# A change to a kernel

A Trainium2 kernel in raw Bass. Each change is traced through the code before it is run; then its result is given, and at the end why.

## The inputs

From the reference program:

~~~python
D_MODEL = 1024
BATCH = 1
SEQ = 256
DEPTH = 1
CHUNK = 64
HEAD_DIM = 64
N_HEADS_SB = 4
N_HEADS_CH = 8
CONV_CH = 256
CONV_WIDTH = 3
N_PREV_CHUNKS = 8
BAND = (N_PREV_CHUNKS + 1) * CHUNK
REL_CLIP = 128
Q_BLOCK = 128
D_SB = N_HEADS_SB * HEAD_DIM
D_CH = N_HEADS_CH * HEAD_DIM
D_MIX = D_SB + D_CH + CONV_CH
D_IN = 3 * D_SB + 3 * D_CH + 3 * CONV_CH
N_OUT_GROUPS = D_MIX // HEAD_DIM
D_FF = ((8 * D_MODEL // 3 + 255) // 256) * 256
EPS = 1e-6
GMLP_WIDTH = 768
GMLP_GROUPS = 4
GMLP_GROUP_DIM = GMLP_WIDTH // GMLP_GROUPS
GMLP_CHUNK = 128
HEADS_PER_GROUP = 4
DILATED_GROUPS = ((128, 1), (512, 4), (2048, 16))
N_ATTN_GROUPS = 3
N_ATTN_HEADS = N_ATTN_GROUPS * HEADS_PER_GROUP
ATTN_WIDTH = N_ATTN_HEADS * HEAD_DIM
ATTN_OUT_WIDTH = HEADS_PER_GROUP * HEAD_DIM
ATTN_BLOCK = 128
ROPE_THETA = 500000.0
ROT_DIM = HEAD_DIM // 4
N_BRANCHES = 2
IN_WIDTH = 2 * GMLP_WIDTH + 3 * ATTN_WIDTH + N_BRANCHES * D_MODEL
D_FF_2 = 2816
_drawn_inputs = setup_inputs
def setup_inputs(seed=0):
    out = dict(first_inputs(seed))
    for name, value in second_inputs(seed + 1).items():
        if name != "x":
            out[name + "_2"] = value
    return out
def setup_inputs(seed=0):
    import zlib
    import numpy as np
    out = dict(_drawn_inputs(seed))
    spreads = {}
    factors = {'q_norm_w': 4.219,
     'k_norm_w': 5.337,
     'out_norm_w': 3.388,
     'ffn_norm_w': 4.665,
     'mix_norm_g_2': 7.198,
     'gmlp_norm_g_2': 27.676,
     'ffn_norm_g_2': 16.537,
     'conv_b_2': 47.222,
     'final_norm_g_2': 8.111,
     'b_spatial_2': 3.419}
    for name, (base, spread) in spreads.items():
        noise = np.random.default_rng([zlib.crc32(name.encode()), seed]).standard_normal(out[name].shape)
        drawn = base * np.exp(spread * noise) if base else spread * noise
        out[name] = __import__('jax').numpy.asarray(drawn.astype(out[name].dtype))
    for name, factor in factors.items():
        out[name] = (out[name] * factor).astype(out[name].dtype)
    return out
~~~

## The kernel

This version passes the check below. Parts that the changes do not touch are left out, as marked.

~~~python
import concourse.bass as bass
from concourse import mybir
import numpy as np
F32 = mybir.dt.float32
F32R = mybir.dt.float32r
I32 = mybir.dt.int32
ALU = mybir.AluOpType
ACT = mybir.ActivationFunctionType
AX = mybir.AxisListType
D = 1024
FF = 2816
NF = FF // 128
KT = D // 128
EPS = 1e-6
BIG = 1.0e30
HOLD = 4
WARM = 10
UNIT = 1024
GROUPS_1 = [(0, 512), (512, 256), (768, 512), (1280, 512), (1792, 512)]
CONV_COLS = [2560, 2816, 2688, 2944, 2304, 2432]
GROUPS_2 = [(1536, 512), (2048, 256), (2304, 512), (2816, 256), (3072, 512), (3584, 256),
            (768, 512), (1280, 256)]
GATES_AHEAD = 2
GATE_COLS = 3840
V_AN, V_ON, V_QK, V_CW, V_GG, V_C2, V_CB, V_N = 0, 8, 16, 18, 24, 30, 96, 118
MAGIC = 1.5 * 2.0 ** 23
TWO_PI = 6.283185307179586
TP_HI = round(TWO_PI * 1024) / 1024
TP_LO = TWO_PI - TP_HI
PI_32 = 3.1415925
INV_FREQ = [1.0, 0.1939227432012558, 0.03760603070259094, 0.007292664609849453, 0.0014142135623842478,
            0.00027424818836152554, 5.3182957344688475e-05, 1.0313385246263351e-05]
TURNS = {8: -1.6105975943630455, 16: 2.3772461169130457, 24: -0.8939688666801969}
def split_angle(v):
    hi = round(TURNS[v] * 1024) / 1024
    return hi, TURNS[v] - hi
def ffn_steps():
    steps = [("up", 0)]
    for f in range(NF):
        steps.append(("gu" if f >= 4 else "g", f))
        if 0 <= f - 2 < NF - HOLD:
            steps.append(("dn", f - 2))
    return steps + [("dn", f) for f in range(NF - HOLD, NF)]
def merge_steps():
    steps = [("gate", d) for d in range(GATES_AHEAD)]
    for d in range(KT):
        if d + GATES_AHEAD < KT:
            steps.append(("gate", d + GATES_AHEAD))
        steps.append(("br", d))
        if 0 <= d - HOLD:
            steps.append(("out", d - HOLD))
    return steps + [("out", d) for d in range(KT - HOLD, KT)]
def weight_units():
    units = []
    def tiles(name, c0):
        units.append([(name, k, c0, 128) for k in range(KT)])
    def groups(name, cols):
        for c0, w in cols:
            per = UNIT // w
            for k in range(0, KT, per):
                units.append([(name, k + i, c0, w) for i in range(per)])
    def ffn(gate, up, up0, down):
        for what, f in ffn_steps():
            if what == "up":
                groups(up, [(up0, 512)])
            elif what == "dn":
                units.append([(down, f, 0, D)])
            else:
                tiles(gate, f * 128)
                if what == "gu":
                    tiles(up, up0 + f * 128)
# ... lines 72 to 91 left out
class Queue:
    def __init__(self, sem):
        self.sem, self.count, self.ops, self.seen = sem, 0, [], {}
    def wait(self, *tokens):
        for sem, value in tokens:
            if self.seen.get(sem.name, 0) < value:
                self.seen[sem.name] = value
                self.ops.append((None, sem, value))
    def __call__(self, fn, *tokens, inc=True):
        self.wait(*tokens)
        self.ops.append([fn, inc])
        if inc:
            self.count += 1
            return (self.sem, self.count)
    def mark(self):
        if not self.ops[-1][1]:
            self.ops[-1][1] = True
            self.count += 1
        return (self.sem, self.count)
    def dma(self, sem, value, fn, *tokens):
        self.wait(*tokens)
        self.ops.append((fn, sem))
        return (sem, value)
    def play(self, eng):
        for op in self.ops:
            if op[0] is None:
                eng.wait_ge(op[1], op[2])
            elif op[1] is True:
                op[0](eng).then_inc(self.sem, 1)
            elif op[1] is False:
                op[0](eng)
            else:
                op[0](eng).then_inc(op[1], 16)
def two_block_program(nc, T, out):
    units = weight_units()
    NU = len(units)
    NR, NH, LA = 4, 7, 5
    def at(off, name, shape, dt=F32):
        return nc.alloc_sbuf_tensor_at(name, shape, dt, offset=off)
    class Arena:
        def __init__(self, lo, hi=229360):
            self.lo, self.hi = lo, hi
        def __call__(self, name, shape, dt=F32):
            off, n = self.lo, 4
            for s in shape[1:]:
                n *= s
            self.lo = off + (n + 31) // 32 * 32
            assert self.lo <= self.hi, (name, self.lo, self.hi)
            return at(off, name, shape, dt)
    M = Arena(16512)
# ... lines 142 to 145 left out
    xa_at = M.lo
    xa_h = M("xa_h", [128, KT, 256], F32R)
    xa_l = M("xa_l", [128, KT, 256], F32R)
    xb_at = M.lo
    xb_h = M("xb_h", [128, KT, 256], F32R)
# ... lines 151 to 168 left out
    pb = [nc.alloc_psum_tensor(f"bank{i}", [128, 512], F32) for i in range(8)]
    def semaphore(name):
        return nc.alloc_semaphore(f"s_{name}")
    sraw = [semaphore(f"raw{i}") for i in range(NR)]
    P, A, V, G = [Queue(semaphore(n)) for n in ("pe", "act", "dve", "pool")]
    S = Queue(None)
    def mm(o, l, r, start, stop, *w, inc=False):
        return P(lambda e: e.matmul(o, l, r, start=start, stop=stop), *w, inc=inc)
    def mm3(o, lh, ll, rh, rl, first, last, *w):
        mm(o, lh, rh, first, False, *w)
        mm(o, lh, rl, False, False)
        mm(o, ll, rh, False, last)
    def tr(o, i):
        P(lambda e: e.transpose(o, i, ident[:, :]), id_tok, inc=False)
    def act(o, i, f, *w, **kw):
        return A(lambda e: e.activation(o, i, f, **kw), *w)
    def copy(o, i, *w, **kw):
        return act(o, i, ACT.Copy, *w, **kw)
    def vcopy(o, i, *w):
        return V(lambda e: e.tensor_copy(o, i), *w)
    def tt(q, o, a, b, op, *w):
        return q(lambda e: e.tensor_tensor(out=o, in0=a, in1=b, op=op), *w)
    def ts(q, o, a, s1, s2, op0, op1, *w):
        if op1 is None:
            return q(lambda e: e.tensor_scalar(o, a, s1, None, op0=op0), *w)
        return q(lambda e: e.tensor_scalar(o, a, s1, s2, op0=op0, op1=op1), *w)
    def stt(o, a, s, b, op0, op1, *w):
        return V(lambda e: e.scalar_tensor_tensor(out=o, in0=a, scalar=s, in1=b, op0=op0, op1=op1), *w)
    def rsum(o, i, *w):
        return V(lambda e: e.tensor_reduce(o, i, AX.X, ALU.add), *w)
    def low(o, src, hi, *w):
        return tt(V, o, src, hi.bitcast(F32), ALU.subtract, *w)
    def low_gain(o, src, gain, hi, *w):
        return stt(o, src, gain, hi.bitcast(F32), ALU.mult, ALU.subtract, *w)
    def memset(o, v, *w):
        return G(lambda e: e.memset(o, v), *w)
    def select(o, pattern, op, fill, base, cm, *w):
        return G(lambda e: e.affine_select(out=o, in_=o, compare_op=op, fill=fill, base=base,
                                           pattern=pattern, channel_multiplier=cm), *w)
    def inv_sqrt(o, i, n, *w):
        return tt(G, o, i, half[:, 0:n], ALU.pow, half_tok, *w)
    def flat(ap):
        return ap.rearrange("p a b -> p (a b)")
    def by64(ap):
        return ap.rearrange("p (g d) -> p g d", d=64)
    def over64(ap):
        return ap.unsqueeze(2).broadcast_to([128, ap.shape[1], 64])
    weights = {"split": 0, "load": 0, "unit": 0, "hold": False}
    raw_tok, whi_tok, wlo_tok, wfree = {}, {}, {}, {}
    loads = [0] * NR
    def load_to(c):
        while weights["load"] <= min(c, NU // 2 - 1):
            n = weights["load"]
            slot = raw[n % NR]
            split_before = [wlo_tok[2 * (n - NR) + 1]] if n >= NR else []
            loads[n % NR] += 1
            tok = S.dma(sraw[n % NR], 16 * loads[n % NR],
                        lambda e, n=n, slot=slot: e.dma_start(slot[:, :], T["w"][n]), *split_before)
            raw_tok[2 * n], raw_tok[2 * n + 1] = tok, tok
            weights["load"] += 1
    def load_halves(u):
        c = u // 2
        for i in range(2):
            o = slice(u % 2 * UNIT + i * 512, u % 2 * UNIT + i * 512 + 512)
            raw_tok[u, i] = S.dma(semaphore(f"first{u}{i}"), 16,
                                  lambda e, o=o: e.dma_start(raw[c][:, o], T["w"][c][:, o]))
        weights["load"] = c + 1
    def load_unit(u):
        c, o = u // 2, slice(u % 2 * UNIT, u % 2 * UNIT + UNIT)
        raw_tok[u] = S.dma(semaphore(f"first{u}"), 16, lambda e: e.dma_start(raw[c][:, o], T["w"][c][:, o]))
        weights["load"] = c + 1
    def split_half(u, i):
        o = slice(i * 512, i * 512 + 512)
        src = raw[u // 2][:, u % 2 * UNIT + i * 512:u % 2 * UNIT + i * 512 + 512]
        h, l = whi[u][:, o], wlo[u][:, o]
        whi_tok[u, i] = copy(h, src, raw_tok[u, i])
        wlo_tok[u, i] = wlo_tok[u] = low(l, src, h, whi_tok[u, i])
        weights["split"] = u + 1
    def split_to(u):
        while weights["split"] <= min(u, NU - 1) and not weights["hold"]:
            n = weights["split"]
            if n >= NH and n - NH not in wfree:
                return
            c = n // 2
# ... lines 253 to 260 left out
    def next_units(n):
        weights["unit"] += n
        return list(range(weights["unit"] - n, weights["unit"]))
    def unit(u):
        split_to(u + LA)
        P.wait(wlo_tok[u])
        return whi[u % NH], wlo[u % NH]
    def release(u):
        wfree[u] = P.mark()
        return wfree[u]
    bank_free = {i: [] for i in range(8)}
    def token_unit(u, ts_, xh, xl, banks, ready):
        h, l = unit(u)
        w = units[u][0][3]
        for t in ts_:
            for i, (_, k, _, _) in enumerate(units[u]):
                first = bank_free[banks[t]] if k == 0 else []
                mm3(pb[banks[t]][:, 0:w], xh[:, k, t * 128:t * 128 + 128], xl[:, k, t * 128:t * 128 + 128],
                    h[:, i * w:(i + 1) * w], l[:, i * w:(i + 1) * w], k == 0, k == KT - 1, *first, *ready(k, t))
    def feature_unit(u, bank, c0, t0, t1, xh, xl, ready):
        h, l = unit(u)
        for k in range(KT):
            first = bank_free[bank] if k == 0 else []
            mm3(pb[bank][:, c0:c0 + t1 - t0], h[:, k * 128:k * 128 + 128], l[:, k * 128:k * 128 + 128],
                xh[:, k, t0:t1], xl[:, k, t0:t1], k == 0, k == KT - 1, *first, *ready(k))
    acc_tok = {}
    def out_unit(u, ts_, lh, ll, first, last, *w, halves=(0, 1)):
        h, l = unit(u)
        for t in ts_:
            for hf in halves:
                bank = 4 + 2 * t + hf
                mm3(pb[bank][:, :], lh[:, t * 128:t * 128 + 128], ll[:, t * 128:t * 128 + 128],
                    h[:, hf * 512:hf * 512 + 512], l[:, hf * 512:hf * 512 + 512], first, last,
                    *(bank_free[bank] if first else []), *w)
                if last:
                    acc_tok[t, hf] = P.mark()
    gain_tok, norm_tok = {}, {"x": [], "xn0": [], "xn1": [], "dst": []}
    ld_row = [semaphore(f"row{i}") for i in range(2)]
    rows = [0, 0]
    def load_gain(slot, name, *w):
        rows[slot] += 1
        gain_tok[name] = S.dma(ld_row[slot], 16 * rows[slot], lambda e: e.dma_start(
            gains[slot][:, :], T[name].broadcast_to([128, D])), *w)
    def add_norm(t, slot, name, to):
# ... lines 305 to 315 left out
        for hf in range(2):
            c = slice(hf * 512, hf * 512 + 512)
            norm_tok[t, hf] = stt(to[:, c], xres[:, t, c], rstd[:, t:t + 1], gains[slot][:, c], ALU.mult, ALU.mult,
                                  g, gain_tok[name])
    def norm_transposes(t, dh, dl):
        for hf in range(2):
            bank = 2 + hf
            P.wait(norm_tok[t, hf], *bank_free[bank])
            for i in range(4):
                c = hf * 512 + i * 128
# ... lines 326 to 367 left out
    ld = {n: semaphore(n) for n in ("vec", "x", "bias", "ws", "bb", "pos")}
    vec_tok = S.dma(ld["vec"], 16, lambda e: e.dma_start(vec[:, :], T["vec"]))
    xt_tok = []
    for k in range(0, KT, 2):
        tok = S.dma(semaphore(f"xt{k}"), 16, lambda e, k=k: e.dma_start(xt[:, k:k + 2, :], T["xt"][:, k:k + 2, :]))
# ... lines 373 to 380 left out
    N = Arena(phase)
# ... lines 382 to 392 left out
    bias = N("bias", [128, 8, 256])
# ... lines 394 to 404 left out
    den = N("den", [128, 16])
# ... lines 406 to 418 left out
    qkg_tok = ts(G, qkg[:, :], qkg[:, :], -0.125, None, ALU.mult, None, g)
    P.wait(one_tok)
    for _ in range(WARM):
        mm(pb[6][:, 0:128], ones[:, :], ones[:, :], True, True)
# ... lines 423 to 429 left out
    def first_group(w, banks):
        for k in range(KT):
            u, o = k // 2, slice(k % 2 * 512, k % 2 * 512 + 512)
            h, l = whi[u][:, o], wlo[u][:, o]
            parts = ((xa_h, h, (xhi_tok[k], whi_tok[u, k % 2])), (xa_l, h, (xtok[k],)), (xa_h, l, (wlo_tok[u, k % 2],)))
            for i, (x, m, toks) in enumerate(parts):
                for t in range(2):
                    mm(pb[banks[t]][:, :], x[:, k, t * 128:t * 128 + 128], m, k == 0 and i == 0, k == KT - 1 and i == 2, *toks)
            if k % 2 == 1:
                release(u)
                split_to(LA)
# ... lines 441 to 445 left out
    def rms_1():
        P.wait(sq_tok, one_tok)
        for t in range(2):
            mm(pb[7][:, t:t + 1], xsq[:, 0, t * 128:t * 128 + 128], ones[:, 0:1], True, True)
        v = ts(V, mean[:, 0:2], pb[7][:, 0:2], 1.0 / D, EPS, ALU.mult, ALU.add, P.mark())
        bank_free[7] = [v]
        return inv_sqrt(rstd[:, 0:2], mean[:, 0:2], 2, v)
    sb = {}
    def sb_transposes():
        P.wait(*sb["qk"])
        for half_, bank in ((0, 4), (1, 5)):
            for b in range(2):
# ... lines 458 to 467 left out
    def sb_score(h):
        b, p0, bank = h // 2, 64 * (h % 2), 4 + h % 2
        zm, sp, _, _ = wk[4 * (h % 2):4 * (h % 2) + 4]
        used_before = sb.get(("out", h - 2), [])
        q, k = qta[p0:p0 + 64, b, :], kta[p0:p0 + 64, b, :]
        mm(pb[bank][:, 0:256], k[:, 0:128], q, True, True, sb["qT"], sb["kT"], *bank_free[bank])
        p = mm(pb[bank][:, 256:384], k[:, 128:256], q[:, 128:256], True, True, inc=True)
        v = tt(V, zm[:, :], pb[bank][:, 0:384], flat(sbmask[:, :, :]), ALU.add, p, sbm_tok, *used_before)
        bank_free[bank] = [v]
        a = act(sp[:, :], zm[:, :], ACT.Abs, v)
        a = act(sp[:, :], sp[:, :], ACT.Exp, a, scale=-1.0)
        sb["sp", h] = act(sp[:, :], sp[:, :], ACT.Ln, a, bias=1.0)
    def sb_logs(h):
        zm, sp, L, gm = wk[4 * (h % 2):4 * (h % 2) + 4]
        sb["L", h] = stt(L[:, :], zm[:, :], 0.0, sp[:, :], ALU.max, ALU.add, sb["sp", h])
        sb["g", h] = stt(gm[:, :], zm[:, :], 0.0, sp[:, :], ALU.min, ALU.subtract)
    def sb_after(h):
        _, _, L, gm = wk[4 * (h % 2):4 * (h % 2) + 4]
        mm(pb[6][:, 0:256], tri[:, :], L[:, 0:256], True, False, sb["L", h], tri_tok, neg_tok, *bank_free[6])
        mm(pb[6][:, 128:256], negs[:, :], L[:, 256:384], False, True)
        p = mm(pb[6][:, 256:384], tri[:, :], L[:, 256:384], True, True, inc=True)
        v = tt(V, gm[:, :], pb[6][:, 0:384], gm[:, :], ALU.add, p, sb["g", h])
        bank_free[6] = [v]
        sb["w", h] = act(gm[:, :], gm[:, :], ACT.Exp, v)
    def sb_out(h):
        gm = wk[4 * (h % 2) + 3]
        c = slice(h * 64, h * 64 + 64)
        o0, o1 = pb[7][:, h * 64:h * 64 + 64], pb[7][:, 256 + h * 64:256 + h * 64 + 64]
        mm(o0, gm[:, 0:128], va[:, 0, c], True, True, sb["w", h], *sb["v"], *bank_free[7])
        mm(o1, gm[:, 128:256], va[:, 0, c], True, False)
        sb["out", h] = [mm(o1, gm[:, 256:384], va[:, 1, c], False, True, inc=True)]
    finishes = [0]
    sq_free, ytok = {0: [], 1: []}, {}
    def finish(bank, kt, ptok, den_col=None, den_tok=None):
        n = finishes[0]
        finishes[0] += 1
# ... lines 504 to 514 left out
        def scaled():
            v.append(tt(V, by64(y[:, :]), by64(src), over64(r8), ALU.mult, g, stok))
        def transposed():
            P.wait(*v)
            for b in range(2):
                for t in range(2):
                    c, i = b * 256 + t * 128, t * 256 + b * 128
                    tr(pb[bank][:, c:c + 128], y[:, i:i + 128])
            p = P.mark()
            gn = [vec[:, V_ON + kt + b:V_ON + kt + b + 1] for b in range(2)]
            for b in range(2):
                a = copy(xb_h[:, kt + b, :], pb[bank][:, b * 256:b * 256 + 256], p, scale=gn[b])
            for b in range(2):
                ytok[kt + b] = low_gain(xb_l[:, kt + b, :], pb[bank][:, b * 256:b * 256 + 256], gn[b],
                                        xb_h[:, kt + b, :], a)
            bank_free[bank] = [ytok[kt + 1]]
        return scaled, transposed
    ch = {}
    def head_norm(x, toks, n):
        m, r = hst[:, n, 0, :], hst[:, n, 1, :]
        for t in range(2):
            s2 = sq[t]
            a = act(s2[:, :], x[:, t, :], ACT.Square, toks[t], *sq_free[t], scale=0.125)
            v = rsum(m[:, 8 * t:8 * t + 8], by64(s2[:, :]), a)
            sq_free[t] = [v]
        g = ts(G, m, m, EPS, None, ALU.add, None, v)
        g = inv_sqrt(r, m, 16, g)
        return lambda: [tt(V, by64(x[:, t, :]), by64(x[:, t, :]), over64(r[:, 8 * t:8 * t + 8]), ALU.mult, g)
                        for t in range(2)]
    def ch_transposes(src, dst, toks, what):
        P.wait(*toks)
        for hf in range(2):
            bank = 4 + hf
            P.wait(*bank_free[bank])
            for b in range(2):
                for t in range(2):
# ... lines 551 to 560 left out
        b, p0, bank, s = h // 2, 64 * (h % 2), 4 + h % 2, wk[h % 4]
        used_before = ch["T", h - 4] if h >= 4 else sb["out", 2] + sb["out", 3]
# ... lines 563 to 565 left out
        for c0, c1, m0, t in ((0, 256, 0, 1), (256, 384, 128, 0)):
# ... lines 567 to 572 left out
        bank_free[bank] = [v]
    def ch_probs(h):
        bank, s, pt = 6 + h % 2, wk[h % 4], wk[4 + h % 4]
        used_before = ch["out", h - 4] if h >= 4 else sb["out", 2] + sb["out", 3]
        P.wait(ch["e", h], *bank_free[bank])
        for i in range(3):
            tr(pb[bank][:, i * 128:i * 128 + 128], s[:, i * 128:i * 128 + 128])
        p = P.mark()
        ch["T", h] = [p]
        ch["pT", h] = copy(pt[:, :], pb[bank][:, 0:384], p, *used_before)
        bank_free[bank] = [ch["pT", h]]
    def ch_out(h):
        bank, pt, c, o = 2 + h // 4, wk[4 + h % 4], slice(h * 64, h * 64 + 64), (h % 4) * 64
        o0, o1 = pb[bank][:, o:o + 64], pb[bank][:, 256 + o:256 + o + 64]
        mm(o1, pt[:, 0:128], vb[:, 0, c], True, False, ch["pT", h], *ch["v"], *bank_free[bank])
        mm(o1, pt[:, 128:256], vb[:, 1, c], False, True)
        ch["out", h] = [mm(o0, pt[:, 256:384], vb[:, 0, c], True, True, inc=True)]
    def ch_finish(g):
        v = V(lambda e: e.reciprocal(rden[:, g * 8:g * 8 + 8], den[:, g * 8:g * 8 + 8]), ch["e", 4 * g + 3])
        return finish(2 + g, 2 + 2 * g, ch["out", 4 * g + 3][0], 8 * g, v)
    cv = {}
    def conv_unit(n):
        bank, c0, ft, u = [0, 0, 1, 1, 0, 0][n], 256 * (n % 2), n // 2, next_units(1)[0]
# ... lines 596 to 607 left out
        elif n in (4, 5):
# ... lines 609 to 615 left out
    def rstd_rows():
        v = [ts(V, dgr[:, t, :], ident[:, :], rstd[:, t:t + 1], None, ALU.mult, None, id_tok, *rstd_tok)
             for t in range(2)]
        def rows():
            P.wait(*v, one_tok, *bank_free[7])
            for t in range(2):
                mm(pb[7][:, t * 128:t * 128 + 128], ones[:, :], dgr[:, t, :], True, True)
            a = copy(rbc[:, :], pb[7][:, 0:256], P.mark())
            bank_free[7] = [a]
            cv["r2bc"] = act(r2bc[:, :], rbc[:, :], ACT.Square, a)
        return rows
# ... lines 627 to 662 left out
    def sb_step(n):
        if 0 <= n - 2 < 4:
            sb_out(n - 2)
        if 0 <= n - 1 < 4:
            sb_after(n - 1)
        if n < 4:
            sb_score(n)
            sb_logs(n)
# ... lines 671 to 732 left out
    def mix_1(k):
        return us[k], xb_h[:, k, :], xb_l[:, k, :], [ytok[k]]
    for k in range(KT - HOLD):
# ... lines 736 to 740 left out
        elif k == 1:
            P.wait(cv["out"], *bank_free[1])
            for t in range(2):
                for ft in range(2):
# ... lines 745 to 753 left out
    def ffn(xh, xl, activation, slot, name, dst, between=lambda f: None):
# ... lines 755 to 762 left out
        done, htok, utok = {}, {}, []
        def gated(f, p):
            g, x, h, l, bank = ga[f % 2], hx[f % 2], hh[f % 6][:, :], hl[f % 6][:, :], (f + 2) % 4
            a = activation(f, g, bank, p)
            u = uf[:, f, :] if f < 4 else pb[bank][:, 256:512]
            v = tt(V, x[:, :], u, g[:, :], ALU.mult, a, *(utok if f < 4 else []))
            bank_free[bank] = [v]
            a = copy(h, x[:, :], v, *([done[f - 6]] if f >= 6 else []))
            htok[f] = low(l, x[:, :], h, a)
            between(f)
        def down(f):
            return hh[f % 6], hl[f % 6], [htok[f]]
        def ready(k, t=1):
            return [norm_tok["T", t, k // 4]]
        def up_transposes():
            for i in range(2):
                P.wait(*xtoks, *bank_free[i])
                for f in range(2):
                    for t in range(2):
                        c = f * 256 + t * 128
                        tr(pb[i][:, c:c + 128], ux[t][:, (2 * i + f) * 128:(2 * i + f) * 128 + 128])
                utok.append(copy(flat(uf[:, 2 * i:2 * i + 2, :]), pb[i][:, :], P.mark()))
                bank_free[i] = [utok[i]]
# ... lines 786 to 812 left out
    def silu(f, g, bank, p):
        return act(g[:, :], pb[bank][:, 0:256], ACT.Silu, p)
    C = Arena(phase + 24 * 1024)
    ws = C("ws", [128, 4, 128])
    bb = C("bb", [128, 6, 128])
    dmask = C("dmask", [128, 3, 256])
# ... lines 819 to 824 left out
    load_gain(0, "ffn_norm_g_2")
    G.wait(*after_mix)
    ws_tok = select(ws[:, :, :], [[0, 4], [1, 128]], ALU.is_ge, 0.0, 0, -1, ws_ld)
    g = G(lambda e: e.iota(dist_i[:, :], [[-1, 256]], base=128, channel_multiplier=1))
# ... lines 829 to 837 left out
    dmask_tok = select(dmask[:, 0, :], [[1, 256]], ALU.is_ge, BIG, 0, -1, g)
    pos_tok = S.dma(ld["pos"], 16, lambda e: e.dma_start(pos_i[:, :], T["pos"]))
    r_, c_, h1, h0, m1, m0, big, small, n_, x_ = [ang[:, i, :] for i in range(10)]
    posf = ang[:, 10, 0:2]
    def step(o, a, s1, s2, op0, op1=None, *w):
        return ts(G, o, a, s1, s2, op0, op1, *w, (G.sem, G.count))
    def plus(o, a, b, op=ALU.add):
        return tt(G, o, a, b, op, (G.sem, G.count))
    def nearest(o, a, scale):
        step(o, a, scale, MAGIC, ALU.mult, ALU.add)
        step(o, o, MAGIC, None, ALU.subtract)
    def take(o, a, n, c):
        step(x_, n, -c, None, ALU.mult)
        plus(o, a, x_)
# ... lines 852 to 861 left out
    parts = ((m1, 8), (h0, 16), (h1, 24))
    step(big, m1, 0.0, None, ALU.mult)
    step(small, m1, 0.0, None, ALU.mult)
    for b, v in parts:
        hi, lo = split_angle(v)
# ... lines 867 to 870 left out
    take(small, small, n_, TP_LO)
    nearest(n_, m0, 1.0 / TWO_PI)
    take(m0, m0, n_, TP_HI)
    take(m0, m0, n_, TP_LO)
    plus(big, big, small)
    plus(r_, big, m0)
    nearest(n_, r_, 1.0 / TWO_PI)
    take(r_, r_, n_, TP_HI)
    take(r_, r_, n_, TP_LO)
    step(r_, r_, PI_32, -PI_32, ALU.min, ALU.max)
    step(c_, r_, 0.0, None, ALU.max)
    step(x_, r_, 0.0, None, ALU.min)
    plus(c_, x_, c_, ALU.subtract)
    ang_tok = [step(c_, c_, TWO_PI / 4, None, ALU.add)]
    def sines(f):
        if f == 12:
            a = act(rope[:, :, 0, :].rearrange("p t i -> p i t"), ang[:, 1, :].rearrange("p (i t) -> p i t", t=2),
                    ACT.Sin, *ang_tok)
            rope_tok.append(a)
            a = act(rope[:, :, 1, :].rearrange("p t i -> p i t"), ang[:, 0, :].rearrange("p (i t) -> p i t", t=2),
                    ACT.Sin)
            rope_tok.append(a)
    rope_tok = []
    ffn(xa_h, xa_l, silu, 1, "mix_norm_g_2", (xb_h, xb_l), sines)
    load_gain(1, "final_norm_g_2", norm_tok[1, 0], norm_tok[1, 1])
    qtok = at(xa_at, "qtok", [128, 2, 768])
    ktok = at(xa_at + 6144, "ktok", [128, 2, 768])
    N = Arena(C.lo)
    qt = N("qt", [128, 6, 256])
    kt = N("kt", [128, 6, 256])
    sc = [N(f"sc{i}", [128, 768]) for i in range(2)]
    pt = [N(f"pt{i}", [128, 768]) for i in range(2)]
    K = Arena(C.lo)
    sg = [K(f"sg{i}", [128, 512]) for i in range(4)]
    mt = K("mt", [128, 512])
    mx = [K(f"mx{i}", [128, 256]) for i in range(2)]
    mh = [K(f"mh{i}", [128, 256], F32R) for i in range(6)]
    ml = [K(f"ml{i}", [128, 256], F32R) for i in range(6)]
    N.lo = max(N.lo, K.lo)
    N2 = Arena(phase, phase + 24 * 1024)
    vtok = N2("vtok", [128, 2, 768])
    zv = N2("zv", [128, 2, 768])
    rtmp = N2("rtmp", [128, 4, 96])
    uT = N2("uT", [128, 6, 256])
    yb = N2("yb", [128, 2, 256])
    yy = [N(f"yy{i}", [128, 512]) for i in range(2)]
    dmin = N("dmin", [128, 16])
    dden = N("dden", [128, 8])
    drec = N("drec", [128, 8])
    vst = N("vst", [128, 6])
    ready_x = lambda k, t: [norm_tok["T", t, k // 4]]
    done = {}
    def group_2(i, dst, c0, func=ACT.Copy):
        w = GROUPS_2[i][1]
        banks = (2 * i % 3, (2 * i + 1) % 3)
        us = next_units(w // 128)
        if i == 0:
            for n, u in enumerate(us):
                if n == 3:
                    norm_transposes(1, xb_h, xb_l)
                token_unit(u, (0,), xb_h, xb_l, banks, ready_x)
        for u in us:
            token_unit(u, (1,) if i == 0 else (0, 1), xb_h, xb_l, banks, ready_x)
            p = release(u)
            if u == us[-1]:
                done[i] = []
                for t in range(2):
                    a = act(dst[:, t, c0:c0 + w], pb[banks[t]][:, 0:w], func, p)
                    bank_free[banks[t]] = [a]
                    done[i].append(a)
            yield
    def rotate(x, toks):
        r = []
        for t in range(2):
            x3 = by64(x[:, t, :])
            x1, x2 = x3[:, :, 0:8], x3[:, :, 8:16]
            cos, sin = [rope[:, t, j, :].unsqueeze(1).broadcast_to([128, 12, 8]) for j in range(2)]
            m = [rtmp[:, j, :].rearrange("p (h d) -> p h d", d=8) for j in range(4)]
            for j, (a, b) in enumerate(((x1, cos), (x2, sin), (x1, sin), (x2, cos))):
                g = tt(G, m[j], a, b, ALU.mult, *toks, *rope_tok, *r)
            tt(G, x1, m[0], m[1], ALU.subtract, g)
            g = tt(G, x2, m[2], m[3], ALU.add)
            r = [g]
        return r
    def qk_transposes(src, dst, b, bank, toks, scale):
        P.wait(*toks, *bank_free[bank])
        for i in range(2):
            for t in range(2):
                tr(pb[bank][:, i * 256 + t * 128:i * 256 + t * 128 + 128], src[:, t, (b + i) * 128:(b + i) * 128 + 128])
        p = P.mark()
        if scale is not None:
            r = copy(flat(dst[:, b:b + 2, :]), pb[bank][:, :], p, scale=scale)
        else:
            r = vcopy(flat(dst[:, b:b + 2, :]), pb[bank][:, :], p)
        bank_free[bank] = [r]
        return r
    STEPS = [(j, t) for j in range(4) for t in (1, 0)]
    dl = {}
    def dl_score(n):
        j, t = STEPS[n]
        s, w = sc[n % 2], 256 if t else 128
        used_before = dl.get(("T", n - 2), [])
        for g in range(3):
            blk, p0 = (4 * g + j) // 2, 64 * (j % 2)
            bank, c = (4 + g // 2, 256 * (g % 2)) if t else (5, 128 * g)
            p = mm(pb[bank][:, c:c + w], qt[p0:p0 + 64, blk, t * 128:t * 128 + 128], kt[p0:p0 + 64, blk, 0:w],
                   True, True, *qT_tok, *kT_tok, *(bank_free[bank] if c == 0 else []), inc=True)
        m0, m1 = dmin[:, 2 * n:2 * n + 1], dmin[:, 2 * n + 1:2 * n + 2]
        def least(o, i, mask, start, res, *w):
            return V(lambda e: e.tensor_tensor_reduce(o, i, mask, 1.0, start, ALU.add, ALU.min, res), *w)
        if t:
            v = least(s[:, 0:512], pb[4][:, :], flat(dmask[:, 0:2, :]), BIG, m0, p, dmask_tok, *used_before)
            bank_free[4] = [v]
            v = least(s[:, 512:768], pb[5][:, 0:256], dmask[:, 2, :], m0, m1, v)
        else:
            v = least(s[:, 0:384].rearrange("p (g k) -> p g k", g=3),
                      pb[5][:, 0:384].rearrange("p (g k) -> p g k", g=3), dmask[:, :, 128:256], BIG, m1,
                      p, dmask_tok, *used_before)
        bank_free[5] = [v]
        dl["e", n] = act(s[:, 0:3 * w], s[:, 0:3 * w], ACT.Exp, v, bias=m1, scale=-1.0,
                         accum_out=dden[:, t * 4 + j:t * 4 + j + 1])
    def dl_probs(n):
        j, t = STEPS[n]
        s, o = sc[n % 2], pt[n % 2]
        used_before = dl.get(("out", n - 2), [])
        nb = 6 if t else 3
        P.wait(dl["e", n])
        for bank, b0, b1 in ((6, 0, min(nb, 4)), (7, 4, nb)):
            if b0 >= b1:
                continue
            P.wait(*bank_free[bank])
            for b in range(b0, b1):
                tr(pb[bank][:, (b - b0) * 128:(b - b0) * 128 + 128], s[:, b * 128:b * 128 + 128])
            p = P.mark()
            d, i = o[:, b0 * 128:b1 * 128], pb[bank][:, 0:(b1 - b0) * 128]
            r = copy(d, i, p, *used_before) if bank == 6 else vcopy(d, i, p, *used_before)
            bank_free[bank] = [r]
            dl["pT", n, bank] = r
        dl["T", n] = [p]
    def dl_out(n):
        j, t = STEPS[n]
        o, kts = pb[3][:, t * 256 + j * 64:t * 256 + j * 64 + 64], 2 if t else 1
        for g in range(3):
            for k in range(kts):
                b = g * kts + k
                c = (4 * g + j) * 64
                mm(o, pt[n % 2][:, b * 128:b * 128 + 128], vtok[:, k, c:c + 64], b == 0, b == 3 * kts - 1,
                   dl["pT", n, 6 if b < 4 else 7], *done[4], *done[5], *(bank_free[3] if n == 0 else []))
        dl["out", n] = [P.mark()]
    def dl_finish():
        v = V(lambda e: e.reciprocal(drec[:, :], dden[:, :]), dl["e", 7])
        v = tt(V, by64(flat(yb[:, :, :])), by64(pb[3][:, :]), over64(drec[:, :]), ALU.mult, dl["out", 7][0], v)
        def transposed():
            P.wait(v)
            for b in range(2):
                for t in range(2):
                    tr(pb[3][:, b * 256 + t * 128:b * 256 + t * 128 + 128], yb[:, t, b * 128:b * 128 + 128])
            o = flat(xa_h[:, 6:8, :])
            a = copy(o, pb[3][:, :], P.mark())
            branch_tok.append(low(flat(xa_l[:, 6:8, :]), pb[3][:, :], o, a))
            bank_free[3] = [branch_tok[-1]]
        return transposed
    branch_tok = []
    def v_norm():
        for t in range(2):
            junk = flat(uT[:, 3 * t:3 * t + 3, :])
            junk_tok.append(act(junk, zv[:, t, :], ACT.Square, *done[6], *done[7], scale=768.0 ** -0.5,
                            accum_out=vst[:, t:t + 1]))
        g = ts(G, vst[:, 2:4], vst[:, 0:2], EPS, None, ALU.add, None, *junk_tok)
        g = inv_sqrt(vst[:, 4:6], vst[:, 2:4], 2, g)
        return [ts(V, zv[:, t, :], zv[:, t, :], vst[:, 4 + t:5 + t], None, ALU.mult, None, g) for t in range(2)]
    mixed_tok, junk_tok = {}, []
    def token_mix(i, toks):
        bank = 4 + i
        P.wait(ws_tok, *toks, *bank_free[bank])
        for c in (2 * i, 2 * i + 1):
            for t in range(2):
                o = (c % 2) * 256 + t * 128
                ga, gb = c * 128 // 192, (c * 128 + 64) // 192
                if ga == gb:
                    mm(pb[bank][:, o:o + 128], zv[:, t, c * 128:c * 128 + 128], ws[:, ga, :], True, True)
                else:
                    mm(pb[bank][0:64, o:o + 128], zv[:, t, c * 128:c * 128 + 64], ws[:, ga, :], True, True)
                    mm(pb[bank][64:128, o:o + 128], zv[:, t, c * 128 + 64:c * 128 + 128], ws[:, gb, :], True, True)
        mixed_tok[i] = P.mark()
    def token_gate(i):
        bank, y = 4 + i, yy[i % 2]
        for c in (2 * i, 2 * i + 1):
            o = (c % 2) * 256
            v = stt(y[:, o:o + 256].rearrange("p (t s) -> p t s", t=2),
                    pb[bank][:, o:o + 256].rearrange("p (t s) -> p t s", t=2), vec[:, V_GG + c:V_GG + c + 1],
                    bb[:, c, :].unsqueeze(1).broadcast_to([128, 2, 128]), ALU.mult, ALU.add, mixed_tok[i], bb_tok, *gate_old[i % 2])
        bank_free[bank] = [v]
        v = tt(V, y[:, :], y[:, :], flat(uT[:, 2 * i:2 * i + 2, :]), ALU.mult, v, u_tok[i])
        o = flat(xa_h[:, 2 * i:2 * i + 2, :])
        a = copy(o, y[:, :], v)
        gate_old[i % 2] = [a]
        branch_tok.append(low(flat(xa_l[:, 2 * i:2 * i + 2, :]), y[:, :], o, a))
    gate_old = {0: [], 1: []}
    u_tok = {}
    def u_unit(c):
        bank = (c // 2) % 3
        u = next_units(1)[0]
        if c % 2 == 1:
            bank_free[bank] = []
        feature_unit(u, bank, 256 * (c % 2), 0, 256, xb_h, xb_l, lambda k: ready_x(k, 0) + ready_x(k, 1))
        p = release(u)
        if c % 2 == 1:
            u_tok[c // 2] = act(flat(uT[:, c - 1:c + 1, :]), pb[bank][:, :], ACT.Gelu, p, *junk_tok)
            bank_free[bank] = [u_tok[c // 2]]
    for i, (dst, c0) in enumerate(((qtok, 0), (qtok, 512))):
        for _ in group_2(i, dst, c0):
            pass
    qr = rotate(qtok, done[0] + done[1])
    for n, _ in enumerate(group_2(2, ktok, 0)):
        if n == 2:
            qT_tok = [qk_transposes(qtok, qt, 0, 4, qr, -0.125), qk_transposes(qtok, qt, 2, 5, qr, -0.125)]
        elif n == 3:
            qT_tok.append(qk_transposes(qtok, qt, 4, 6, qr, -0.125))
    for _ in group_2(3, ktok, 512):
        pass
    kr = rotate(ktok, done[2] + done[3])
    for n, _ in enumerate(group_2(4, vtok, 0)):
        if n == 2:
            kT_tok = [qk_transposes(ktok, kt, 2 * i, b, kr, None) for i, b in enumerate((7, 4, 5))]
        elif n == 3:
            dl_score(0)
    for n, _ in enumerate(group_2(5, vtok, 512)):
        dl_score(1 + n)
        dl_probs(n)
    for n, _ in enumerate(group_2(6, zv, 0, ACT.Gelu)):
        dl_score(3 + n)
        dl_out(n)
        dl_probs(2 + n)
    for n, _ in enumerate(group_2(7, zv, 512, ACT.Gelu)):
        if n == 0:
            dl_score(7)
        dl_out(4 + n)
        dl_probs(6 + n)
    vn = v_norm()
    u_unit(0)
    dl_out(6)
    u_unit(1)
    dl_out(7)
    attended = dl_finish()
    u_unit(2)
    token_mix(0, vn)
    attended()
    u_unit(3)
    token_mix(1, vn)
    token_gate(0)
    u_unit(4)
    token_mix(2, vn)
    u_unit(5)
    token_gate(1)
    token_gate(2)
    held = []
    sg_tok, m_tok, sum_tok = {}, {}, {}
    def merge_gate(d):
        bank = d % 2
        for b, u in enumerate(next_units(2)):
            if b == 1:
                bank_free[bank] = []
            feature_unit(u, bank, 256 * b, 0, 256, xb_h, xb_l, lambda k: [])
            p = release(u)
        sg_tok[d] = act(sg[d % 4][:, :], pb[bank][:, :], ACT.Sigmoid, p, *sum_tok.get(d - 4, []))
        bank_free[bank] = [sg_tok[d]]
    def merge(d):
        bank, u = 2 + d % 2, next_units(1)[0]
        h, l = unit(u)
        P.wait(*branch_tok, *bank_free[bank])
        for k in range(KT):
            c = 0 if k < 6 else 256
            mm3(pb[bank][:, c:c + 256], h[:, k * 128:k * 128 + 128], l[:, k * 128:k * 128 + 128],
                xa_h[:, k, :], xa_l[:, k, :], k in (0, 6), k in (5, 7))
        p = release(u)
        v = tt(V, mt[:, :], pb[bank][:, :], sg[d % 4][:, :], ALU.mult, p, sg_tok[d])
        bank_free[bank] = [v]
        x, h, l = mx[d % 2], mh[d % 6][:, :], ml[d % 6][:, :]
        v = tt(V, x[:, :], mt[:, 0:256], mt[:, 256:512], ALU.add, v)
        sum_tok[d] = [v]
        a = copy(h, x[:, :], v, *out_done.get(d - 6, []))
        m_tok[d] = low(l, x[:, :], h, a)
    out_done = {}
    for what, d in merge_steps():
        if what == "gate":
            merge_gate(d)
        elif what == "br":
            merge(d)
        else:
# ... lines 1161 to 1164 left out
            else:
                held.append((u, mh[d % 6], ml[d % 6], [m_tok[d]]))
    held_out(held, 0, "ffn_norm_g_2", (xb_h, xb_l))
    def conv_gelu(f, g, bank, p):
        w = [vec[:, V_C2 + 3 * f + j:V_C2 + 3 * f + j + 1] for j in range(3)]
        a = act(g[:, :], pb[bank][:, 0:256], ACT.Identity, p, scale=w[2], bias=vec[:, V_CB + f:V_CB + f + 1])
        v = stt(g[:, 1:256], pb[bank][:, 0:255], w[1], g[:, 1:256], ALU.mult, ALU.add, a)
        v = stt(g[:, 2:256], pb[bank][:, 0:254], w[0], g[:, 2:256], ALU.mult, ALU.add, v)
        return act(g[:, :], g[:, :], ACT.Gelu, v)
    ffn(xb_h, xb_l, conv_gelu, 1, "final_norm_g_2", None)
    ends = []
    for t in range(2):
        for hf in range(2):
            c = slice(hf * 512, hf * 512 + 512)
            s = semaphore(f"out{t}{hf}")
            src = (xn if t == 0 else last)[:, c]
            ends.append(S.dma(s, 16, lambda e, src=src, t=t, c=c: e.dma_start(out[:, t, c], src), norm_tok[t, hf]))
    S.wait(*ends)
    play(nc, S, P, A, V, G)
def play(nc, S, P, A, V, G):
    with nc.Block() as block:
        @block.sync
        def _(e):
            S.play(e)
        @block.tensor
        def _(e):
            P.play(e)
        @block.scalar
        def _(e):
            A.play(e)
        @block.vector
        def _(e):
            V.play(e)
        @block.gpsimd
        def _(e):
            G.play(e)
def host_layout(I):
    def tiles(v):
        return v.reshape(-1, 128).T
# ... lines 1204 to 1216 left out
    qk = np.stack([np.tile(I[n][0], 2) for n in ("q_norm_w", "k_norm_w")], axis=1)
# ... lines 1218 to 1233 left out
def kernel(**inputs):
# ... lines 1235 to 1239 left out
    for n, a in laid.items():
        a = np.ascontiguousarray(a)
        arrays[f"in_{n}_dram"] = a
        args[n] = nc.dram_tensor(f"in_{n}_dram", a.shape, mybir.dt.from_np(a.dtype), kind="ExternalInput").ap()
    out = nc.dram_tensor("out_0_dram", (128, 2, D), F32, kind="ExternalOutput").ap()
# ... lines 1245 to 1248 left out
~~~

## The check

Each version is built for the chip and then run in the instruction-level simulator with its race detector on. The run must end, and the outputs must be finite and agree with the reference within bounds. A version can fail by a data race, a semaphore race, a deadlock, NaN or inf, wrong values, a read of memory that it has not written, or a refusal by the build. The simulator fills memory that was never written with NaN and refuses most reads of bytes that still belong to an earlier tile.

## Change 1, to the kernel above

~~~diff
--- before.py
+++ after.py
@@ -196,6 +196,8 @@
         return V(lambda e: e.scalar_tensor_tensor(out=o, in0=a, scalar=s, in1=b, op0=op0, op1=op1), *w)
     def rsum(o, i, *w):
         return V(lambda e: e.tensor_reduce(o, i, AX.X, ALU.add), *w)
+    def reciprocal(o, i, *w):
+        return V(lambda e: e.reciprocal(o, i), *w)
     def low(o, src, hi, *w):
         return tt(V, o, src, hi.bitcast(F32), ALU.subtract, *w)
     def low_gain(o, src, gain, hi, *w):
@@ -912,7 +914,6 @@
     zv = N2("zv", [128, 2, 768])
     rtmp = N2("rtmp", [128, 4, 96])
     uT = N2("uT", [128, 6, 256])
-    yb = N2("yb", [128, 2, 256])
     yy = [N(f"yy{i}", [128, 512]) for i in range(2)]
     dmin = N("dmin", [128, 16])
     dden = N("dden", [128, 8])
@@ -964,72 +965,74 @@
             r = vcopy(flat(dst[:, b:b + 2, :]), pb[bank][:, :], p)
         bank_free[bank] = [r]
         return r
-    STEPS = [(j, t) for j in range(4) for t in (1, 0)]
+    STEPS = [(p, t) for p in range(2) for t in (1, 0)]
     dl = {}
-    def dl_score(n):
-        j, t = STEPS[n]
-        s, w = sc[n % 2], 256 if t else 128
-        used_before = dl.get(("T", n - 2), [])
+    def dl_scores(m):
+        p, t = STEPS[m]
+        w = 256 if t else 128
+        scored = {}
         for g in range(3):
-            blk, p0 = (4 * g + j) // 2, 64 * (j % 2)
-            bank, c = (4 + g // 2, 256 * (g % 2)) if t else (5, 128 * g)
-            p = mm(pb[bank][:, c:c + w], qt[p0:p0 + 64, blk, t * 128:t * 128 + 128], kt[p0:p0 + 64, blk, 0:w],
-                   True, True, *qT_tok, *kT_tok, *(bank_free[bank] if c == 0 else []), inc=True)
-        m0, m1 = dmin[:, 2 * n:2 * n + 1], dmin[:, 2 * n + 1:2 * n + 2]
-        def least(o, i, mask, start, res, *w):
-            return V(lambda e: e.tensor_tensor_reduce(o, i, mask, 1.0, start, ALU.add, ALU.min, res), *w)
-        if t:
-            v = least(s[:, 0:512], pb[4][:, :], flat(dmask[:, 0:2, :]), BIG, m0, p, dmask_tok, *used_before)
-            bank_free[4] = [v]
-            v = least(s[:, 512:768], pb[5][:, 0:256], dmask[:, 2, :], m0, m1, v)
-        else:
-            v = least(s[:, 0:384].rearrange("p (g k) -> p g k", g=3),
-                      pb[5][:, 0:384].rearrange("p (g k) -> p g k", g=3), dmask[:, :, 128:256], BIG, m1,
-                      p, dmask_tok, *used_before)
-        bank_free[5] = [v]
-        dl["e", n] = act(s[:, 0:3 * w], s[:, 0:3 * w], ACT.Exp, v, bias=m1, scale=-1.0,
-                         accum_out=dden[:, t * 4 + j:t * 4 + j + 1])
-    def dl_probs(n):
-        j, t = STEPS[n]
-        s, o = sc[n % 2], pt[n % 2]
-        used_before = dl.get(("out", n - 2), [])
+            for i in range(2):
+                r = slice(64 * i, 64 * i + 64)
+                bank, c = (4 + 2 * i + g // 2, 256 * (g % 2)) if t else (5 + 2 * i, 128 * g)
+                scored[i] = mm(pb[bank][:, c:c + w], qt[r, 2 * g + p, t * 128:t * 128 + 128], kt[r, 2 * g + p, 0:w],
+                               True, True, *qT_tok, *kT_tok, *(bank_free[bank] if c == 0 else []), inc=g == 2)
+        for i in range(2):
+            s, b0, b1, n = sc[i], 4 + 2 * i, 5 + 2 * i, 2 * m + i
+            m0, m1 = dmin[:, 2 * n:2 * n + 1], dmin[:, 2 * n + 1:2 * n + 2]
+            den, inv = dden[:, n:n + 1], drec[:, n:n + 1]
+            turned = dl.get(("T", m - 1, i), [])
+            def least(o, i, mask, start, res, *w):
+                return V(lambda e: e.tensor_tensor_reduce(o, i, mask, 1.0, start, ALU.add, ALU.min, res), *w)
+            if t:
+                v = least(s[:, 0:512], pb[b0][:, :], flat(dmask[:, 0:2, :]), BIG, m0, scored[i], dmask_tok, *turned)
+                bank_free[b0] = [v]
+                v = least(s[:, 512:768], pb[b1][:, 0:256], dmask[:, 2, :], m0, m1, v)
+            else:
+                v = least(s[:, 0:384].rearrange("p (g k) -> p g k", g=3),
+                          pb[b1][:, 0:384].rearrange("p (g k) -> p g k", g=3), dmask[:, :, 128:256], BIG, m1,
+                          scored[i], dmask_tok, *turned)
+            bank_free[b1] = [v]
+            a = act(s[:, 0:3 * w], s[:, 0:3 * w], ACT.Exp, v, bias=m1, scale=-1.0, accum_out=den)
+            dl["e", m, i] = (a, den, inv)
+        for i in range(2):
+            a, den, inv = dl["e", m, i]
+            v = reciprocal(inv, den, a)
+            dl["p", m, i] = ts(V, sc[i][:, 0:3 * w], sc[i][:, 0:3 * w], inv, None, ALU.mult, None, v)
+    def dl_probs(m):
+        t = STEPS[m][1]
         nb = 6 if t else 3
-        P.wait(dl["e", n])
-        for bank, b0, b1 in ((6, 0, min(nb, 4)), (7, 4, nb)):
-            if b0 >= b1:
-                continue
-            P.wait(*bank_free[bank])
-            for b in range(b0, b1):
-                tr(pb[bank][:, (b - b0) * 128:(b - b0) * 128 + 128], s[:, b * 128:b * 128 + 128])
-            p = P.mark()
-            d, i = o[:, b0 * 128:b1 * 128], pb[bank][:, 0:(b1 - b0) * 128]
-            r = copy(d, i, p, *used_before) if bank == 6 else vcopy(d, i, p, *used_before)
-            bank_free[bank] = [r]
-            dl["pT", n, bank] = r
-        dl["T", n] = [p]
-    def dl_out(n):
-        j, t = STEPS[n]
-        o, kts = pb[3][:, t * 256 + j * 64:t * 256 + j * 64 + 64], 2 if t else 1
+        for i in range(2):
+            P.wait(dl["p", m, i])
+            for bank, b0, b1 in ((4 + 2 * i, 0, min(nb, 4)), (5 + 2 * i, 4, nb)):
+                if b0 >= b1:
+                    continue
+                P.wait(*bank_free[bank])
+                for b in range(b0, b1):
+                    tr(pb[bank][:, (b - b0) * 128:(b - b0) * 128 + 128], sc[i][:, b * 128:b * 128 + 128])
+                p = P.mark()
+                d, o = pt[i][:, b0 * 128:b1 * 128], pb[bank][:, 0:(b1 - b0) * 128]
+                r = (copy if b0 == 0 and (t or i == 0) else vcopy)(d, o, p, *dl.get(("out", m - 1), []))
+                bank_free[bank] = [r]
+                dl["pT", m, i, b0] = r
+            dl["T", m, i] = [p]
+    def dl_out(m):
+        p, t = STEPS[m]
+        kts = 2 if t else 1
         for g in range(3):
             for k in range(kts):
                 b = g * kts + k
-                c = (4 * g + j) * 64
-                mm(o, pt[n % 2][:, b * 128:b * 128 + 128], vtok[:, k, c:c + 64], b == 0, b == 3 * kts - 1,
-                   dl["pT", n, 6 if b < 4 else 7], *done[4], *done[5], *(bank_free[3] if n == 0 else []))
-        dl["out", n] = [P.mark()]
+                for i in range(2):
+                    c = (4 * g + 2 * p + i) * 64
+                    mm(pb[3][64 * i:64 * i + 64, p * 256 + t * 128:p * 256 + t * 128 + 128], vtok[:, k, c:c + 64],
+                       pt[i][:, b * 128:b * 128 + 128], b == 0, b == 3 * kts - 1, dl["pT", m, i, 0 if b < 4 else 4],
+                       *done[4], *done[5], *(bank_free[3] if m == 0 else []))
+        dl["out", m] = [P.mark()]
     def dl_finish():
-        v = V(lambda e: e.reciprocal(drec[:, :], dden[:, :]), dl["e", 7])
-        v = tt(V, by64(flat(yb[:, :, :])), by64(pb[3][:, :]), over64(drec[:, :]), ALU.mult, dl["out", 7][0], v)
-        def transposed():
-            P.wait(v)
-            for b in range(2):
-                for t in range(2):
-                    tr(pb[3][:, b * 256 + t * 128:b * 256 + t * 128 + 128], yb[:, t, b * 128:b * 128 + 128])
-            o = flat(xa_h[:, 6:8, :])
-            a = copy(o, pb[3][:, :], P.mark())
-            branch_tok.append(low(flat(xa_l[:, 6:8, :]), pb[3][:, :], o, a))
-            bank_free[3] = [branch_tok[-1]]
-        return transposed
+        o = flat(xa_h[:, 6:8, :])
+        a = copy(o, pb[3][:, :], *dl["out", 3])
+        branch_tok.append(low(flat(xa_l[:, 6:8, :]), pb[3][:, :], o, a))
+        bank_free[3] = [branch_tok[-1]]
     branch_tok = []
     def v_norm():
         for t in range(2):
@@ -1094,29 +1097,33 @@
         if n == 2:
             kT_tok = [qk_transposes(ktok, kt, 2 * i, b, kr, None) for i, b in enumerate((7, 4, 5))]
         elif n == 3:
-            dl_score(0)
+            dl_scores(0)
     for n, _ in enumerate(group_2(5, vtok, 512)):
-        dl_score(1 + n)
-        dl_probs(n)
+        if n == 1:
+            dl_probs(0)
     for n, _ in enumerate(group_2(6, zv, 0, ACT.Gelu)):
-        dl_score(3 + n)
-        dl_out(n)
-        dl_probs(2 + n)
+        if n == 0:
+            dl_out(0)
+            dl_scores(1)
+        elif n == 2:
+            dl_probs(1)
+        elif n == 3:
+            dl_out(1)
+            dl_scores(2)
     for n, _ in enumerate(group_2(7, zv, 512, ACT.Gelu)):
-        if n == 0:
-            dl_score(7)
-        dl_out(4 + n)
-        dl_probs(6 + n)
+        if n == 1:
+            dl_probs(2)
     vn = v_norm()
     u_unit(0)
-    dl_out(6)
+    dl_out(2)
+    dl_scores(3)
     u_unit(1)
-    dl_out(7)
-    attended = dl_finish()
     u_unit(2)
+    dl_probs(3)
     token_mix(0, vn)
-    attended()
     u_unit(3)
+    dl_out(3)
+    dl_finish()
     token_mix(1, vn)
     token_gate(0)
     u_unit(4)
~~~

### Trace

**1. Hunks in order, no judgement.**
- A `reciprocal` helper on V is added.
- `yb` (2,048 B, the last tile of `N2`) is removed.
- `STEPS` becomes four steps m = 0..3: (0,1), (0,0), (1,1), (1,0), each covering two heads i = 0, 1.
- `dl_scores` uses banks 4, 5 for i=0 and 6, 7 for i=1, with `sc[i]`, `dmin`, `dden`, `drec`. It also normalises `sc[i]` in place.
- `dl_probs` transposes into banks 4/5 and 6/7 and fills `pt[i]`.
- `dl_out` writes bank 3 already transposed, at partitions 64i.
- `dl_finish` copies bank 3 to `xa_h[:, 6:8]` and `xa_l[:, 6:8]`.
- The driver loops re-space the calls.

**2. Names and allocation.** `yb` has no remaining printed use, and being last in `N2`, its removal moves no other tile. `n = 2*m + i` runs 0..7. `dmin` columns 2n, 2n+1 reach 15 of 16, and `dden` and `drec` column n reaches 7 of 8. In `dl_scores` nothing reassigns `p`. The inner `least` has its own `*w`, so `3 * w` still uses the integer. Each deferred lambda sits inside a helper and captures that helper's parameters, so loop variables do not leak.

**3. Score indices.** The old block was `(4 * g + j) // 2` with start partition `64 * (j % 2)`. With j = 2p+i this is 2g+p and 64i, which the new lines write.
- For m=0, t=1: i=0 puts g=0 at bank 4 column 0, g=1 at bank 4 column 256, g=2 at bank 5 column 0. i=1 does the same in banks 6 and 7.
- For m=1, t=0: columns 0, 128, 256 of banks 5 and 7.

`inc=g == 2` makes the final `scored[i]` a real token; the earlier None values are overwritten. Could the two row tiles (partitions 0–63 and 64–127) run together into one bank? The Trainium skill's PSUM page forbids that, but i selects disjoint bank pairs. One increment on the last matmul covers a head's three, because the TensorE page states that matmuls complete in program order.

**4. Bank waits for scores.** Column 0 is the first write in each bank, and it carries `bank_free[bank]`.
- m=0: banks 4, 5, 7 were last freed by the K transposes and bank 6 by the third Q transpose. All are issued before group 4's n=3, and `qT_tok` and `kT_tok` are complete lists there.
- m=1: banks 5, 7 wait for the second copies of `dl_probs(0)`.
- m=2: 4, 6 wait for the copies of `dl_probs(1)`; 5, 7 for `least` of m=1.
- m=3: 5, 7 wait for the copies of `dl_probs(2)`.

No bank is rewritten ahead of its reader.

**5. The softmax chain on `sc[i]`.** The first `least` writes `s`, waiting for `scored[i]` and `turned`. The second, reading `m0` as start, waits for `v`. Exp waits for the last `v` and fills `den`. Then `reciprocal(inv, den, a)` waits for ScalarE, and the in-place `ts` waits for the reciprocal's token. Does the `ts` read `sc[i]` before Exp has landed? V had to pass the wait on `a` in front of the reciprocal, so no. The same-engine read of `inv`, which the VectorE page warns is stale without a semaphore, has its wait on `v`. The scalar is `[128,1]` fp32 and its tensor is in SBUF: legal. The row minimum contributes exp(0) = 1 to `den`, so the reciprocal is finite.

**6. Reuse of `sc` and `pt`.** `dl_scores(m)` waits for `("T", m-1, i)`. Driver order is scores 0, probs 0, out 0, scores 1, probs 1, out 1, scores 2, probs 2, out 2, scores 3, probs 3, out 3, so from m=1 on each key exists when `dl.get` asks. `T` is the last mark of that head and covers both banks' transposes. Copies into `pt[i]` wait for `("out", m-1)`, whose mark follows both heads' matmuls.

The loop trips exist: groups 4 and 6 are 512 wide (n = 0..3), groups 5 and 7 are 256 wide (n = 0, 1). `dl_probs(0)` falls at group 5 n=1, and `dl_out(0)` at group 6 n=0, after `done[5]` is set.

**7. Probabilities.** At t=1, blocks 0–3 go to the lower bank and 4–5 to the upper. At t=0, three blocks go to bank 4 or 6 only. The transposes wait for `dl["p", m, i]`, hence for the scaled values and, transitively, for the `least` reads of those banks. `dl_out` picks key 4 only for b ≥ 4, which arises only when t=1, where the key exists.

**8. Accumulation in bank 3.** At m=0 the matmuls alternate i=0, i=1 over b=0..5, with start at b=0 for each i. Both target columns 0:128 of bank 3, one on partitions 0–63, one on 64–127. Does the start of i=1 clear the bits of i=0's open group? The PSUM page says a starting matmul clears bits in the bank only over the quadrants it writes, and that groups in different quadrants are independent. i=0 owns quadrants 0–1, i=1 quadrants 2–3. Later steps' starts clear bits of other columns but leave their data. K is 128 for both, so these are column tiles, not row tiles, and they may share a bank. Shapes: `vtok` [128,64] against `pt` [128,128] gives [64,128].

**9. Layout of the result.** Before, block b of the transposed `yb` put head 2b+i, feature d, on partition 64i+d, column b*256 + t*128 + token. The new destination is the same with p for b. The per-query factor now multiplies query rows before transposition, so the algebra is unchanged.

**10. `dl_finish`.** The copy waits for `dl["out", 3]`, the last of the ordered bank 3 writes. `low` waits for `a`, so ScalarE and VectorE do not read bank 3 together. `xa_h[:, 6:8]` covers bytes 6144–8191 of that region, which `ktok` shared. Its K transposes precede the output matmuls on TensorE, so its readers are done. `merge` waits for `branch_tok`, and `merge(1)` also for `bank_free[3]`.

**11. Neighbouring tiles and banks.** `token_mix(0)` needs bank 4 from the m=3 copy, `token_mix(1)` bank 5 from m=3's `least`, `token_mix(2)` bank 6 from m=3's `vcopy`; each is current when the call is made. `K` overlays `qt`, `kt`, `sc`, `pt`: `sg` is written after a TensorE release that follows all score and output matmuls; `mt`, `mx`, `mh` and `ml` come later in the same chain. `vtok` and `zv` are not rewritten in the printed lines before the merge.

**12. Deadlock.** Every wait names a token already issued, so program order is itself a valid execution. `P.mark()` in the new functions always follows a matmul or transpose, never a bare wait. `held_out` and `finish` are partly left out; their unseen lines do not decide any step above.

**13. Weighing.** Nothing traced fails. The riskiest new access is the interleaved pair of accumulation groups in bank 3, closed by the slice `pb[3][64 * i:64 * i + 64, ...]`, which keeps the groups in separate quadrants. Were that modelled bank-wide, the version would fail. The forecast is a pass.

Verdict before the run: it passes the check (chance of passing: 86 in 100).

### Result

The version passed the check. It also gave the right result on a Trainium2 chip.

## Why change 1 passed

A near version read memory that it had not written, or went out of bounds:

~~~text
RuntimeError: Attempt to read data for sbuf tensor dden_185 (id: 142) accessed memory that's potentially conflicting with
  - sq1_122 (line 130, 
~~~

From that version to this one:

~~~diff
--- before.py
+++ after.py
@@ -197,4 +197,6 @@
     def rsum(o, i, *w):
         return V(lambda e: e.tensor_reduce(o, i, AX.X, ALU.add), *w)
+    def reciprocal(o, i, *w):
+        return V(lambda e: e.reciprocal(o, i), *w)
     def low(o, src, hi, *w):
         return tt(V, o, src, hi.bitcast(F32), ALU.subtract, *w)
@@ -996,5 +998,5 @@
         for i in range(2):
             a, den, inv = dl["e", m, i]
-            v = V(lambda e: e.reciprocal(inv, den), a)
+            v = reciprocal(inv, den, a)
             dl["p", m, i] = ts(V, sc[i][:, 0:3 * w], sc[i][:, 0:3 * w], inv, None, ALU.mult, None, v)
     def dl_probs(m):
~~~

The place where this most easily breaks is the deferred reciprocal. `V(...)` only appends a lambda, and `play` calls it after the whole program is traced. In `dl_scores`, `den` and `inv` are rebound in loops over `i`, and a lambda reads their values at the call. The line that keeps it right is `v = reciprocal(inv, den, a)`: the helper's own parameters `o` and `i` hold the slices of that trip.

The near version wrote `V(lambda e: e.reciprocal(inv, den), a)` in the loop. At m=0 both lambdas then saw the i=1 slices, `dden` and `drec` column 1. The first still waited only for the `a` of i=0, the Exp that fills column 0. It could therefore read column 1 before the Exp of i=1 wrote it, while those bytes still belonged to an earlier tile. That fits the message's read of `dden_185` conflicting with `sq1_122`. The message is cut and names no instruction, so this first reciprocal is the likely reader.

`drec` column 0 would also have stayed unwritten, though `ts` reads it: its helper keeps the right `inv`. The rule, that a closure sees the last binding, is Python's; that the call comes after the loop is in `Queue` and `play`.

The trace in hindsight. The forecast was right. Step 2 decided it: each lambda "sits inside a helper and captures that helper's parameters". That is exactly what the near version lacks, though step 13 ranked the bank 3 groups as the riskier access. Step 8 is false in "Both target columns 0:128 of bank 3": m=0 is (p, t) = (0, 1), so `p * 256 + t * 128` gives columns 128:256. The quadrant argument is unaffected. Step 11 is false for `zv`: `v_norm`, printed before the merge, scales it in place on VectorE. That does no harm, because `token_mix` waits for `vn` and `dl_out` reads only `vtok` and `pt`. The result settles the bank 3 doubt: the simulator accepted the groups and the chip gave the right result. Step 12 sets `held_out` and `finish` aside as left out, and nothing above rests on them.

To carry over. When a change adds a deferred lambda inside a loop of a builder that plays its queues later, check that every name in it is bound per trip, by a helper's parameters or a default argument, and not left to the loop's last value.
